# A change to a kernel

A Trainium2 kernel in raw Bass. Each change is traced through the code before it is run; then its result is given, and at the end why.

## The inputs

From the reference program:

~~~python
D_MODEL = 1024
BATCH = 1
SEQ = 1024
DEPTH = 1
EPS = 1e-6
RWKV_HEADS = 8
RWKV_HEAD_DIM = 64
D_RWKV = RWKV_HEADS * RWKV_HEAD_DIM
DECAY_LORA = 64
AAA_LORA = 64
GATE_LORA = 128
LN_X_EPS = 64e-5
MLA_HEADS = 8
QK_NOPE_DIM = 64
QK_ROPE_DIM = 32
QK_HEAD_DIM = QK_NOPE_DIM + QK_ROPE_DIM
V_HEAD_DIM = 64
D_MLA = MLA_HEADS * V_HEAD_DIM
Q_LORA = 256
KV_LORA = 128
ROPE_THETA = 10000.0
Q_BLOCK = 128
RWKV_COLS = 3 * D_RWKV + DECAY_LORA + AAA_LORA + GATE_LORA
MLA_COLS = Q_LORA + KV_LORA + QK_ROPE_DIM
N_BRANCHES = 2
D_IN = RWKV_COLS + MLA_COLS + N_BRANCHES * D_MODEL
D_BRANCH = 512
N_GROUPS = 4
EXPERTS_PER_GROUP = 8
N_EXPERTS = N_GROUPS * EXPERTS_PER_GROUP
TOP_K = 2
D_EXPERT = 256
kernel_name = "hybrid_rwkv7_mla_hmoe_adaln_block"
~~~

The reference program's inputs, by name, type and shape:

~~~text
x: float32 [1, 1024, 1024]
c: float32 [1, 1024]
positions: int32 [1, 1024]
w_ada: float32 [1, 1024, 6144]
b_ada: float32 [1, 6144]
g_norm_mix: float32 [1, 1024]
w_in: float32 [1, 1024, 4256]
mu_shift: float32 [1, 1792]
w0: float32 [1, 512]
w_decay_up: float32 [1, 64, 512]
a0: float32 [1, 512]
w_a_up: float32 [1, 64, 512]
w_g_up: float32 [1, 128, 512]
k_k: float32 [1, 512]
k_a: float32 [1, 512]
r_k: float32 [1, 8, 64]
ln_x_w: float32 [1, 512]
ln_x_b: float32 [1, 512]
g_q_a: float32 [1, 256]
w_uq: float32 [1, 256, 768]
g_kv_a: float32 [1, 128]
w_ukv: float32 [1, 128, 1024]
q_norm: float32 [1, 96]
k_norm: float32 [1, 96]
w_branch: float32 [1, 2, 512, 1024]
w_out: float32 [1, 1024, 1024]
g_norm_ffn: float32 [1, 1024]
w_router_group: float32 [1, 1024, 4]
b_router_group: float32 [1, 4]
w_router_expert: float32 [1, 1024, 32]
b_router_expert: float32 [1, 32]
w_e_gate: float32 [1, 32, 1024, 256]
w_e_up: float32 [1, 32, 1024, 256]
w_e_down: float32 [1, 32, 256, 1024]
~~~

## The kernel

This version passes the check below. Parts that the changes do not touch are left out, as marked.

~~~python
import math
from contextlib import ExitStack, contextmanager
import numpy as np
import concourse.bass as bass
from concourse import mybir
P = 128
D = 1024
SEQ = 1024
KD = D // P
NT = SEQ // P
EPS = 1e-6
HEADS = 8
N = 64
D_RWKV = HEADS * N
CT = D_RWKV // P
# ... lines 16 to 20 left out
QKD = 96
# ... lines 22 to 27 left out
SURE = 2 * SEQ // P
CHUNK = 64
# ... lines 30 to 37 left out
AX = mybir.AxisListType
# ... lines 39 to 107 left out
    for _ in range(3):
# ... lines 109 to 120 left out
def build(nc, x, c, w_ada, b_ada, g_norm_mix, g_norm_ffn, w_decay_up, w_a_up, w_g_up, g_q_a, w_uq, g_kv_a,
# ... lines 122 to 130 left out
    y_dram = nc.dram_tensor("expert_rows", (NBLK * P, D), f32, kind="Internal").ap()
    ctx = ExitStack()
    with ctx:
        def sb(st, name, shape, dt=f32):
            return st.enter_context(nc.sbuf_tensor(name, shape, dt))
# ... lines 136 to 145 left out
        def sem(st, name):
            taken.append(st.enter_context(nc.semaphore(name)))
            return taken[-1]
        def sems(st, *names):
            return [sem(st, n) for n in names]
# ... lines 151 to 158 left out
                    def _(pool):
                        for s_ in taken:
                            pool.sem_clear(s_)
                taken.clear()
        ps = ctx.enter_context(nc.psum_tensor("ps", [P, 8, 512], f32))
# ... lines 164 to 169 left out
        YTM = sb(ctx, "YTM", [P, CT, SEQ])
# ... lines 171 to 180 left out
        def C(name):
            a, b = CONST[name]
            return cst[:, a:b]
# ... lines 184 to 240 left out
                def _(sp):
                    sp.dma_start(ccol[:], c[0].rearrange("(p k) -> p k", k=KD)).then_inc(c_in, 16)
                    for b in range(CH):
                        sp.dma_start(wbuf[:, b], w_ada_v[:, :, b * 512:(b + 1) * 512]).then_inc(w_in_s[b], 16)
                    for dst, src in ((brow, b_ada[:, 0:2 * D]), (gmix, g_norm_mix)):
                        sp.dma_start(dst[:], src.broadcast_to(list(dst.shape))).then_inc(b_in, 16)
                    sp.dma_start(cst[:], consts).then_inc(const_in, 16)
                    sp.dma_start(pc[:], pcol).then_inc(const_in, 16)
                    sp.wait_ge(const_in, 32)
                @block.scalar
                def _(act):
                    act.wait_ge(c_in, 16)
                    nc.scalar.activation(csig[:], ccol[:], ACT.Sigmoid).then_inc(c_sig, 1)
                @block.vector
                def _(dve):
                    link = Chain(dve, dch)
                    dve.wait_ge(c_sig, 1)
                    link(nc.vector.tensor_tensor(csig[:], csig[:], ccol[:], ALU.mult))
                    nc.vector.tensor_copy(crep[:], csig[:].unsqueeze(2).broadcast_to([P, KD, P])).then_inc(c_rep, 1)
                    dve.wait_ge(b_in, 32)
                    for b in range(CH):
                        dve.wait_ge(mod_mm, b + 1)
                        cols = slice(b * 512, (b + 1) * 512)
                        nc.vector.tensor_tensor(mod[:, cols], ps[:, b], brow[:, cols], ALU.add).then_inc(mod_ev, 1)
                    dve.wait_ge(mod_ev, CH)
                    nc.vector.scalar_tensor_tensor(SC_M, SC_M, 1.0, gmix[:], ALU.add, ALU.mult).then_inc(dch, 1)
                @block.tensor
                def _(pe):
                    pe.wait_ge(c_rep, 1)
                    for b in range(CH):
                        pe.wait_ge(w_in_s[b], 16)
                        for k in range(KD):
                            m = nc.tensor.matmul(ps[:, b], crep[:, k], wbuf[:, b, k],
                                                 start=(k == 0), stop=(k == KD - 1))
                        m.then_inc(mod_mm, 1)
# ... lines 276 to 283 left out
        with phase() as st:
# ... lines 285 to 304 left out
            with nc.Block() as block:
# ... lines 306 to 435 left out
                def _(pe):
# ... lines 437 to 461 left out
                    def column_tile(b):
                        for n in range(2):
                            at = slice(n * 512, (n + 1) * 512)
# ... lines 465 to 485 left out
        with phase() as st:
# ... lines 487 to 497 left out
            with nc.Block() as block:
                @block.sync
                def _(sp):
                    sp.dma_start(wup[0:64], w_decay_up[0]).then_inc(up_in, 16)
                    sp.dma_start(wup[64:128], w_a_up[0]).then_inc(up_in, 16)
                    sp.dma_start(sel[:], norm_sel).then_inc(sel_in, 16)
                    sp.wait_ge(up_in, 32)
                    sp.wait_ge(sel_in, 16)
                @block.gpsimd
                def _(pool):
                    nc.gpsimd.memset(lw_pad[:, CT * SEQ:], 0.0)
                @block.scalar
                def _(act):
# ... lines 511 to 516 left out
                    for c_ in range(CT):
                        act.wait_ge(up_mm, 2 * c_ + 1)
                        nc.scalar.activation(lw[:, c_], ps[:, 0:2].rearrange("p a n -> p (a n)"), ACT.Sigmoid,
                                             bias=PC("w0", c_)).then_inc(dec, 1)
                        act.wait_ge(up_mm, 2 * c_ + 2)
                        nc.scalar.activation(aa[:, c_], ps[:, 2:4].rearrange("p a n -> p (a n)"), ACT.Sigmoid,
                                             bias=PC("a0", c_)).then_inc(a_done, 1)
# ... lines 524 to 576 left out
        with phase() as st:
# ... lines 578 to 593 left out
            S = sb(st, "S", [P, 2, CT, N])
# ... lines 595 to 620 left out
            with nc.Block() as block:
                @block.gpsimd
                def _(pool):
# ... lines 624 to 632 left out
                    for j in range(NT):
# ... lines 634 to 643 left out
                        for ch in range(2):
                            end = ex[:, 0, :, (ch + 1) * CHUNK - 1:(ch + 1) * CHUNK]
# ... lines 646 to 670 left out
                def _(act):
                    def exponentials():
                        nc.scalar.activation(ex[:, 2:4], ex[:, 2:4], ACT.Exp, scale=DECAY).then_inc(sm["ex"], 1)
                        nc.scalar.activation(ex[:, 0], cum[:], ACT.Exp, scale=DECAY).then_inc(sm["ex"], 1)
                        nc.scalar.activation(ex[:, 1], cum[:], ACT.Exp, scale=-DECAY).then_inc(sm["ex"], 1)
                    act.wait_ge(sm["pre"], 2)
                    exponentials()
                    for j in range(NT):
# ... lines 679 to 681 left out
                        nc.scalar.activation(tok[:].rearrange("p a c n -> p (a c n)"),
                                             ps[:, 1:4].rearrange("p a n -> p (a n)"), ACT.Copy).then_inc(sm["tok"], 1)
# ... lines 684 to 704 left out
                        for c_ in range(2):
# ... lines 706 to 708 left out
                            nc.scalar.activation(S[:, 1 - c_].rearrange("p c n -> p (c n)"), ps[:, 6 + c_, 0:CT * N],
                                                 ACT.Copy).then_inc(sm["st_ev"], 1)
                @block.vector
                def _(dve):
# ... lines 713 to 722 left out
                    def exponents(before):
                        nc.vector.tensor_tensor(ex[:, 2], cum[:], before, ALU.subtract).then_inc(sm["pre"], 1)
                        end = chunks(cum[:])[:, :, CHUNK - 1:CHUNK]
# ... lines 726 to 730 left out
                    for j in range(NT):
# ... lines 732 to 750 left out
                        for g in range(2):
                            for hp in range(2):
                                wait("pair", 2 * g + hp + 1)
# ... lines 754 to 787 left out
                def _(pe):
                    pe.wait_ge(init, 1 + CT)
                    pe.sem_inc(over, 1)
                    for j in range(NT):
# ... lines 792 to 795 left out
                                m = nc.tensor.transpose(ps[:, bank, c_ * P:(c_ + 1) * P], src[:, c_], C("ident"))
# ... lines 797 to 810 left out
                        for c_ in range(CT):
# ... lines 812 to 814 left out
                            for i, src in enumerate((bd, kd)):
                                for hp in range(2):
                                    half = slice(64 * hp, 64 * hp + 64)
                                    for rows in CHROWS:
                                        at = (c_ % 2) * 4 * CHUNK + i * 2 * CHUNK
# ... lines 820 to 823 left out
                                    if c_ % 2 and i:
                                        m.then_inc(sm["pair"], 1)
# ... lines 826 to 876 left out
                        for h in range(HEADS):
                            c_, half = head(h)
                            at = slice(c_ * N, (c_ + 1) * N)
# ... lines 880 to 885 left out
                        for c_ in range(CT):
                            at = slice(c_ * N, (c_ + 1) * N)
                            for ch, rows in enumerate(CHROWS):
                                for h in (2 * c_, 2 * c_ + 1):
                                    half = head(h)[1]
                                    nc.tensor.matmul(ps[half, 4 + ch, at], wu[rows, h, 0], tok_rows(0, h)[rows],
                                                     start=True, stop=True)
                            for ch, rows in enumerate(CHROWS):
                                for h in (2 * c_, 2 * c_ + 1):
                                    half = head(h)[1]
                                    nc.tensor.matmul(ps[half, 6 + ch, at], tok_rows(0, h)[rows], wu[rows, h, 1],
                                                     start=(c_ == 0), stop=False, skip_group_check=True)
                            for ch, rows in enumerate(CHROWS):
                                for h in (2 * c_, 2 * c_ + 1):
                                    half = head(h)[1]
# ... lines 901 to 903 left out
                        for c_ in range(CT):
                            for ch, rows in enumerate(CHROWS):
                                for h in (2 * c_, 2 * c_ + 1):
                                    half = head(h)[1]
# ... lines 908 to 912 left out
                        for ch in range(2):
                            if ch == 1:
                                wait("st_ev", 1)
                            for h in range(HEADS):
                                c_, half = head(h)
# ... lines 918 to 924 left out
                            for h in range(HEADS):
                                c_, half = head(h)
# ... lines 927 to 935 left out
        with phase() as st:
# ... lines 937 to 946 left out
            wg_in, cent, sq_s, var_s, root, yn, tr, gm, aff, fin, y_out, dch = sems(
# ... lines 948 to 950 left out
            with nc.Block() as block:
                @block.sync
                def _(sp):
                    sp.dma_start(wg[:], w_g_up[0]).then_inc(wg_in, 16)
                    rows2.load_bias(sp)
                    rows4.load_bias(sp)
                    for j in range(2):
                        sp.dma_start(gffn[QUARTERS[j]], g_norm_ffn[:, j * 512:(j + 1) * 512].broadcast_to([32, 512]))\
                          .then_inc(rows4.b_in, 16)
                    rows2.load(sp)
                    rows4.load(sp)
                    sp.wait_ge(fin, 2 * NT)
                    sp.dma_start(yr_dram, yT[:].rearrange("p c s -> p (c s)")).then_inc(y_out, 16)
                    rows2.store(sp, 1)
                    rows4.store(sp, 2)
                    sp.wait_ge(y_out, 16)
                @block.vector
                def _(dve):
                    link = Chain(dve, dch)
                    for t in range(NT):
# ... lines 971 to 976 left out
                        if t:
                            dve.wait_ge(sq_s, t)
                            nc.vector.tensor_reduce(var[:, (t - 1) * HEADS:t * HEADS], by_head(sq[:, (t - 1) % 2]),
                                                    AX.X, ALU.add).then_inc(var_s, 1)
                    dve.wait_ge(sq_s, NT)
                    nc.vector.tensor_reduce(var[:, (NT - 1) * HEADS:], by_head(sq[:, (NT - 1) % 2]),
                                            AX.X, ALU.add).then_inc(var_s, 1)
                    dve.wait_ge(var_s, NT)
                    nc.vector.tensor_scalar(var[:], var[:], 1.0 / N, LN_EPS, ALU.mult, ALU.add).then_inc(var_s, 1)
# ... lines 986 to 1006 left out
                    dve.wait_ge(rows4.done, 1)
                    nc.vector.scalar_tensor_tensor(rows4.row[0:64], rows4.row[0:64], 1.0, gffn[:], ALU.add, ALU.mult)\
                      .then_inc(rows4.done, 1)
                @block.gpsimd
                def _(pool):
                    rows2.replicate(nc.gpsimd)
                    rows4.replicate(nc.gpsimd)
                @block.scalar
                def _(act):
# ... lines 1016 to 1022 left out
                    for t in range(NT):
# ... lines 1024 to 1026 left out
                        for c_ in range(CT):
                            nc.scalar.activation(part[:, t % 2, c_], ps[:, t % 2, c_ * P:(c_ + 1) * P], ACT.Identity,
                                                 scale=PC("ln_w", c_), bias=PC("ln_b", c_)).then_inc(aff, 1)
                @block.tensor
                def _(pe):
# ... lines 1032 to 1034 left out
                    for t in range(NT):
# ... lines 1036 to 1039 left out
                        for c_ in range(CT):
                            m = nc.tensor.transpose(ps[:, t % 2, c_ * P:(c_ + 1) * P], yc[:, t, c_ * P:(c_ + 1) * P],
                                                    C("ident"))
# ... lines 1043 to 1059 left out
        QK, QB = 2 * HEADS, 3
        with ExitStack() as st5:
            qkT = sb(st5, "qkT", [P, QK, SEQ])
            vv = sb(st5, "vv", [P, NT, HEADS, N])
            with phase() as st:
                zm = sb(st, "zm5", [P, NT, MLA_COLS])
                wuq = sb(st, "wuq", [P, 2, HEADS * QKD])
                wukv = sb(st, "wukv", [P, HEADS * P])
                g_lat = sb(st, "g_lat", [P, Q_LORA + KV_LORA])
                g_row = sb(st, "g_row", [P, 2, QKD])
                gain = sb(st, "gain", [P, QK, QKD])
# ... lines 1071 to 1079 left out
                qk = sb(st, "qk", [P, QB, QK, QKD])
                sqk = sb(st, "sqk", [P, QK, QKD])
# ... lines 1082 to 1084 left out
                z_in, z_out, m_in, w_in5, lat, root, dch, ang_s, trig_s, zn_s, trl, trl_ev, up, q_ev, v_ev, k_ev, pe_ev, sq_s, \
                    ssn_s, nroot, nrm, gained, roped, trq, trq_a, trq_d, gain_s = sems(
                        st, "z_in", "z_out", "m_in", "w_in5", "lat", "root5", "dch5", "ang_s", "trig_s", "zn_s", "trl", "trl_ev", "up5",
                        "q_ev", "v_ev", "k_ev", "pe_ev", "sq_s5", "ssn_s", "nroot", "nrm", "gained", "roped", "trq",
                        "trq_a", "trq_d", "gain_s")
                with nc.Block() as block:
                    @block.sync
                    def _(sp):
                        sp.dma_start(zm[:].rearrange("p t n -> p (t n)"), zm_dram).then_inc(m_in, 16)
                        sp.dma_start(posi[:], pos).then_inc(m_in, 16)
                        sp.dma_start(g_row[:].rearrange("p a n -> p (a n)"),
                                     qk_gain.broadcast_to([P, 2 * QKD])).then_inc(m_in, 16)
                        sp.dma_start(g_lat[:, 0:Q_LORA], g_q_a.broadcast_to([P, Q_LORA])).then_inc(m_in, 16)
                        sp.dma_start(g_lat[:, Q_LORA:], g_kv_a.broadcast_to([P, KV_LORA])).then_inc(m_in, 16)
                        sp.dma_start(wuq[:], w_uq[0].rearrange("(k p) n -> p k n", p=P)).then_inc(w_in5, 16)
                        sp.dma_start(wukv[:], w_ukv[0]).then_inc(w_in5, 16)
                        sp.wait_ge(z_in, 1)
                        free = y_dram[SURE * P:].rearrange("(a b p) d -> a p b d", p=P, b=8)
                        for a_ in range(free.shape[0]):
                            sp.dma_start(free[a_], zrow[:].unsqueeze(1).broadcast_to([P, 8, D])).then_inc(z_out, 16)
                        sp.wait_ge(z_out, 16 * free.shape[0])
                    @block.gpsimd
                    def _(pool):
# ... lines 1108 to 1116 stand in the diff
                                pool.wait_ge(trq, 4 * (t - QB + 1))
                            nc.gpsimd.tensor_copy(
                                qk[:, t % QB, HEADS:, N:QKD],
                                zm[:, t, Q_LORA + KV_LORA:].unsqueeze(1).broadcast_to([P, HEADS, ROPE])).then_inc(pe_ev, 1)
                        rope_keys(0)
                        for t in range(NT):
                            if t + 1 < NT:
                                rope_keys(t + 1)
                            pool.wait_ge(nrm, t + 1)
                            nc.gpsimd.tensor_tensor(qk[:, t % QB], qk[:, t % QB], gain[:], ALU.mult)\
                              .then_inc(gained, 1)
                    @block.scalar
                    def _(act):
                        act.wait_ge(m_in, 80)
                        n = 0
                        for t in range(NT):
                            for i, (a, b) in enumerate(((0, Q_LORA), (Q_LORA, Q_LORA + KV_LORA))):
# ... lines 1134 to 1136 left out
                                nc.scalar.activation(junk[:, 0:b - a], zm[:, t, a:b], ACT.Square,
                                                     accum_out=sl[:, i, t:t + 1]).then_inc(lat, 1)
# ... lines 1139 to 1143 left out
                        def latents_out(t):
                            act.wait_ge(trl, t + 1)
                            nc.scalar.activation(znT[:, t % 2].rearrange("p a n -> p (a n)"), ps[:, t % 2, 0:3 * P],
                                                 ACT.Copy).then_inc(trl_ev, 1)
                        def queries_out(t):
# ... lines 1149 to 1151 left out
                            nc.scalar.activation(qk[:, t % QB, 0:HEADS].rearrange("p (a h) n -> p a (h n)", a=2),
                                                 ps[:, 2:4, 0:4 * QKD], ACT.Copy).then_inc(q_ev, 1)
# ... lines 1154 to 1159 left out
                        def values_out(t):
                            kv = ps[:, 4:6].rearrange("p a n -> p (a n)").rearrange("p (h n) -> p h n", n=P)
                            nc.scalar.activation(vv[:, t], kv[:, :, N:P], ACT.Copy).then_inc(v_ev, 1)
# ... lines 1163 to 1170 left out
                        for t in range(NT):
# ... lines 1172 to 1177 left out
                            for g in (0, 2):
                                act.wait_ge(trq, 4 * t + g + 1)
                                nc.scalar.activation(qkT[0:QKD, 4 * g:4 * g + 4, t * P:(t + 1) * P],
                                                     ps[0:QKD, 6 + g % 2].rearrange("p (h n) -> p h n", h=4), ACT.Copy)\
                                   .then_inc(trq_a, 1)
                    @block.vector
                    def _(dve):
# ... lines 1185 to 1189 left out
                        link(nc.vector.tensor_tensor(ang[:], posf[:].unsqueeze(2).broadcast_to([P, NT, 16]),
# ... lines 1191 to 1217 left out
                        def keys_out(t):
# ... lines 1219 to 1222 left out
                            nc.vector.tensor_copy(qk[:, t % QB, HEADS:, 0:N], kv[:, :, 0:N]).then_inc(k_ev, 1)
                        def mean_squares(t):
                            dve.wait_ge(sq_s, t + 1)
                            nc.vector.tensor_reduce(ssn[:, t], sqk[:], AX.X, ALU.add).then_inc(ssn_s, 1)
# ... lines 1227 to 1238 left out
                        for t in range(NT):
                            b = t % QB
                            dve.wait_ge(nroot, t + 1)
                            link(nc.vector.reciprocal(ssn[:, t], ssn[:, t]))
                            nc.vector.tensor_tensor(qk[:, b], qk[:, b],
                                                    ssn[:, t].unsqueeze(2).broadcast_to([P, QK, QKD]), ALU.mult)\
# ... lines 1245 to 1256 left out
                            for i in range(2):
                                tri = trig[:, i, t].unsqueeze(1).broadcast_to([P, QK, 16])
                                for j in range(2):
                                    link(nc.vector.tensor_tensor(rot[:, i, j], qk[:, b, :, N + 16 * j:N + 16 * j + 16],
                                                                 tri, ALU.mult))
                            nc.vector.tensor_tensor(qk[:, b, :, N:N + 16], rot[:, 1, 0], rot[:, 0, 1],
                                                    ALU.subtract).then_inc(roped, 1)
                            nc.vector.tensor_tensor(qk[:, b, :, N + 16:QKD], rot[:, 1, 1], rot[:, 0, 0],
# ... lines 1265 to 1270 left out
                    def _(pe):
                        pe.wait_ge(w_in5, 32)
                        def latent_transposes(t):
# ... lines 1274 to 1276 left out
                            for i in range(3):
                                m = nc.tensor.transpose(ps[:, t % 2, i * P:(i + 1) * P],
                                                        zn[:, t % 2, i * P:(i + 1) * P], C("ident"))
                            m.then_inc(trl, 1)
                        def up_projections(t):
# ... lines 1282 to 1286 left out
                            for i in range(2):
                                for k in range(2):
                                    nc.tensor.matmul(ps[:, 2 + i, 0:4 * QKD], znT[:, t % 2, k],
                                                     wuq[:, k, i * 4 * QKD:(i + 1) * 4 * QKD],
# ... lines 1291 to 1295 left out
                        for t in range(2):
                            latent_transposes(t)
                            up_projections(t)
                        for t in range(NT):
                            if t + 2 < NT:
                                latent_transposes(t + 2)
                                up_projections(t + 2)
                            pe.wait_ge(roped, 2 * t + 2)
                            for g in range(4):
                                done = trq_d if g % 2 else trq_a
                                if 2 * t + g // 2:
                                    pe.wait_ge(done, 2 * t + g // 2)
                                for i in range(4):
                                    m = nc.tensor.transpose(ps[0:QKD, 6 + g % 2, i * P:(i + 1) * P],
                                                            qk[:, t % QB, 4 * g + i], C("ident"))
# ... lines 1311 to 1327 stand in the diff
                        gate_weights(sp, 0, 0)
                        for j in range(KD // PIECE):
                            rows = slice(PIECE * j, PIECE * (j + 1))
                            sp.dma_start(hraw[:, 1, rows], h_pieces[:, rows]).then_inc(h_in7[j], 16)
# ... lines 1332 to 1441 stand in the diff
        with phase() as st:
            M = alias("M", [P, 2, KD, SEQ])
            G = sb(st, "G", [P, 2, KD, SEQ])
            hs = alias("hs", [P, 2, KD, SEQ])
            sb(st, "hraw_place", [P, 2, KD, SEQ])
            wh = alias("wh7", [P, 2, 1024])
            gt = sb(st, "gt7", [P, 2, 1024])[:, 0]
            wl = alias("wl7", [P, 2, 1024])
            sb(st, "wraw7_place", [P, 2, 1024])
            hh, hl = hs[:, 0], hs[:, 1]
            yl, yh = yr[:, 0:CT], yr[:, CT:2 * CT]
            ml, mh = M[:, 0], M[:, 1]
            vh = hs[:, 0, 0:CT]
            wo_l = hs[:, 1]
            def wo_h(k):
                return hs[:, 0, (k + CT) % KD]
            y_in, wo_in, gt_in, x_in7, w_hi, w_lo, h_hi, h_lo, y_hi, y_lo, v_hi, v_lo, g_mm, g_ev, b_mm, mer, m_add, \
                m_hi, m_lo, wo_hi, wo_lo, o_mm, o_ev, o_add = sems(
# ... lines 1460 to 1466 left out
            with nc.Block() as block:
                @block.sync
                def _(sp):
# ... lines 1470 to 1487 left out
                    sp.dma_start(gt, mod_dram[:, 2 * D:3 * D].broadcast_to([P, D])).then_inc(gt_in, 16)
                @block.tensor
                def _(pe):
                    def gate_tile(i, br, first):
                        pe.wait_ge(w_lo, 2 * i + (br + 1))
                        if not first:
                            pe.wait_ge(g_ev, 2 * i + (br - 1))
                        for k in range(KD):
                            if first and br == 0 and k % PIECE == 0:
                                pe.wait_ge(h_lo, k // PIECE + 1)
                            cols = slice(k * P, (k + 1) * P)
                            for n in range(2):
                                at = slice(n * 512, (n + 1) * 512)
                                m = three(ps[:, 4 * br + n], (wh[:, br, cols], wl[:, br, cols]),
                                          (hh[:, k, at], hl[:, k, at]), k, KD)
# ... lines 1503 to 1508 left out
                    def branch_tile(i, b, first):
                        pe.wait_ge(w_lo, 2 * i + (b + 1 + N_GATES))
                        for br, mov in enumerate(((yh, yl), (vh, v_lo7))):
                            if first:
# ... lines 1513 to 1517 left out
                            for n in range(2):
                                at = slice(n * 512, (n + 1) * 512)
# ... lines 1520 to 1530 left out
                    for t in range(NT):
                        if t >= 4:
                            pe.wait_ge(o_ev, t - 3)
                        rows = slice(t * P, (t + 1) * P)
                        for k in range(KD):
# ... lines 1536 to 1538 left out
                            for n in range(2):
                                at = slice(n * 512, (n + 1) * 512)
# ... lines 1541 to 1544 left out
                def _(act):
# ... lines 1546 to 1565 left out
                    for br in range(2):
                        gate(KD - 1, br)
                        if br:
                            high_part(vh, YTM[:]).then_inc(v_hi, 1)
# ... lines 1570 to 1589 left out
                def _(dve):
# ... lines 1591 to 1607 left out
                    low_part(v_lo7[:], YTM[:], vh).then_inc(v_lo, 1)
# ... lines 1609 to 1640 left out
                    for t in range(NT):
# ... lines 1642 to 1645 left out
                        nc.vector.tensor_tensor(tmp, flat(ps[:, 2 * (t % 4):2 * (t % 4) + 2]),
                                                gt, ALU.mult).then_inc(o_ev, 1)
                        dve.wait_ge(o_ev, t + 1)
                        nc.vector.tensor_tensor(x1[:, t], x1[:, t], tmp, ALU.add).then_inc(o_add, 1)
        with phase() as st:
# ... lines 1651 to 1666 left out
            both = sb(st, "both", [P, NT, NE])
# ... lines 1668 to 1674 left out
            mods, ssq, msq, root, h2_s, h2_mid, tr, tr_ev, lmm, lg_s, dch, ge, gx, mm8, z_s, plc, tb_s, x1_out = sems(
# ... lines 1676 to 1679 left out
            with nc.Block() as block:
                @block.sync
                def _(sp):
                    sp.dma_start(scf[:], mod_dram[:, 4 * D:5 * D].broadcast_to([P, D])).then_inc(mods, 16)
                    sp.dma_start(shf[:], mod_dram[:, 3 * D:4 * D].broadcast_to([P, D])).then_inc(mods, 16)
                    sp.dma_start(wr[:], w_router).then_inc(mods, 16)
                    sp.dma_start(br_[:], b_router.broadcast_to([P, NG + NE])).then_inc(mods, 16)
                    sp.dma_start(tok_i[:], tokens).then_inc(mods, 16)
                    sp.dma_start(x1_dram, x1[:].rearrange("p t d -> p (t d)")).then_inc(x1_out, 16)
                    for t in range(NT):
                        sp.wait_ge(h2_s, t + 1)
                        sp.dma_start(h2_v[t], h2[:, t % 3]).then_inc(h2_out[t % 3], 16)
                    sp.wait_ge(x1_out, 16)
                    for b in range(3):
                        sp.wait_ge(h2_out[b], 16 * len(range(b, NT, 3)))
                @block.gpsimd
                def _(pool):
                    nc.gpsimd.memset(zero_i[:], 0).then_inc(z_s, 1)
                    pool.wait_ge(z_s, 1)
                    pool.dma_start(slot_dram.rearrange("(p b) a -> p (b a)", p=P), zero_i[:]).then_inc(scattered, 16)
                    pool.wait_ge(scattered, 16)
                    pool.wait_ge(mods, 80)
                    pool.wait_ge(plc, 2)
                    for i in range(2):
                        for t in range(NT):
                            pool.indirect_dma_start(
                                out=slot_dram, in_=tok_i[:, t:t + 1], in_offset=None,
                                out_offset=bass.IndirectOffsetOnAxis(ap=place[:, i, t:t + 1].bitcast(u32), axis=0),
                            ).then_inc(scattered, 16)
                    pool.wait_ge(scattered, 16 + 2 * NT * 16)
                @block.scalar
                def _(act):
                    for t in range(NT):
                        if t:
                            act.wait_ge(ssq, t)
                        nc.scalar.activation(junk[:], x1[:, t], ACT.Square, accum_out=ss[:, t:t + 1]).then_inc(ssq, 1)
                    act.wait_ge(msq, 1)
                    nc.scalar.activation(ss[:], ss[:], ACT.Sqrt).then_inc(root, 1)
                    for t in range(NT):
                        for g in range(2):
# ... lines 1720 to 1722 left out
                            nc.scalar.activation(h2T[:, t % 2, 4 * g:4 * g + 4].rearrange("p a b -> p (a b)"),
                                                 ps[:, 2 * (t % 2) + g], ACT.Copy).then_inc(tr_ev, 1)
                    act.wait_ge(ge, 1)
                    nc.scalar.activation(g1[:], g1[:], ACT.Exp).then_inc(gx, 1)
                    act.wait_ge(ge, 2)
                    nc.scalar.activation(m1[:, 2], m1[:, 2], ACT.Exp).then_inc(gx, 1)
                @block.vector
                def _(dve):
# ... lines 1731 to 1754 left out
                    def wide(ap, n):
# ... lines 1756 to 1764 left out
                    V.tensor_tensor(g1[:], G, wide(gsum[:], NG), ALU.subtract).then_inc(ge, 1)
# ... lines 1766 to 1815 left out
                def _(pe):
# ... lines 1817 to 1839 left out
                    nc.tensor.matmul(ps[:, 6, 0:NT * NE], C("before"), sel, start=True, stop=True)
                    nc.tensor.matmul(ps[:, 7, 0:NT * NE], C("ones"), sel, start=True, stop=True).then_inc(mm8, 1)
        xst.close()
        with phase() as st:
# ... lines 1844 to 1853 left out
            gt_in, xt_s, xt_ev, gmm, sg_s, hid_mid, hid_s, ht, ht_ev, dmm, y_ev, stored, listed = sems(
# ... lines 1855 to 1864 left out
            with nc.Block() as block:
                @block.sync
                def _(sp):
                    sp.dma_start(gt[:], mod_dram[:, 5 * D:6 * D].broadcast_to([P, D])).then_inc(gt_in, 16)
                    n = steps(sp)
                    with sp.Fori(0, n) as i:
                        for b in range(B):
                            e = sp.value_load(table[0:1, bass.ds(B * i + b, 1)], min_val=0, max_val=NE - 1)
                            one = lambda v: v[bass.ds(e, 1)].rearrange("a p k n -> (a p) k n")
                            m = B * i + b
                            sp.wait_ge(gmm, m + (1 - B + FREE))
                            sp.dma_start(gu[:, b, 0], one(wg_v)).then_inc(gu_in[b], 16)
                            sp.dma_start(gu[:, b, 1], one(wu_v)).then_inc(gu_in[b], 16)
                            sp.wait_ge(dmm, 2 * m + (2 - 2 * B + FREE))
                            sp.dma_start(dn[:, b], one(wd_v)).then_inc(dn_in[b], 16)
# ... lines 1880 to 1907 left out
                                last = nc.tensor.transpose(ps[:, g, j * P:(j + 1) * P], rows[:, 4 * g + j], C("ident"))
# ... lines 1909 to 1915 left out
                            last = nc.tensor.transpose(ps[:, 4, k * P:(k + 1) * P], hrows[:, k], C("ident"))
# ... lines 1917 to 2037 left out
                def _(pool):
                    for t in range(NT):
                        for i in range(2):
                            pool.indirect_dma_start(
                                out=rows[:, 2 * t + i], out_offset=None, in_=y_dram,
                                in_offset=bass.IndirectOffsetOnAxis(ap=place[:, i, t:t + 1].bitcast(u32), axis=0))\
                                .then_inc(r_in[2 * t + i], 16)
                @block.vector
                def _(dve):
                    for t in range(NT):
                        dve.wait_ge(x1_in[t], 16)
                        for i in range(2):
                            dve.wait_ge(r_in[2 * t + i], 16)
                            if i:
                                dve.wait_ge(acc, 2 * t + 1)
                            nc.vector.scalar_tensor_tensor(x1[:, t], rows[:, 2 * t + i], top[:, i, t:t + 1], x1[:, t],
                                                           ALU.mult, ALU.add).then_inc(acc, 1)
                @block.sync
                def _(sp):
                    for t in range(NT):
                        sp.dma_start(x1[:, t], x1_v[:, t]).then_inc(x1_in[t], 16)
                    for t in range(NT):
                        sp.wait_ge(acc, 2 * t + 2)
                        sp.dma_start(out_v[t], x1[:, t]).then_inc(o_out, 16)
                    sp.wait_ge(o_out, 16 * NT)
# ... lines 2063 to 2074 left out
~~~

## The check

Each version is built for the chip and then run in the instruction-level simulator with its race detector on. The run must end, and the outputs must be finite and agree with the reference within bounds. A version can fail by a data race, a semaphore race, a deadlock, NaN or inf, wrong values, a read of memory that it has not written, or a refusal by the build. The simulator fills memory that was never written with NaN and refuses most reads of bytes that still belong to an earlier tile.

## Change 1, to the kernel above

~~~diff
--- before.py
+++ after.py
@@ -1108,9 +1108,9 @@
                         nc.gpsimd.memset(zrow[:], 0.0).then_inc(z_in, 1)
                         pool.wait_ge(m_in, 80)
                         for i in range(2):
-                            nc.gpsimd.tensor_copy(gain[:, i * HEADS:(i + 1) * HEADS],
-                                                  g_row[:, i].unsqueeze(1).broadcast_to([P, HEADS, QKD]))\
-                              .then_inc(gain_s, 1)
+                            nc.gpsimd.tensor_scalar(gain[:, i * HEADS:(i + 1) * HEADS],
+                                                    g_row[:, i].unsqueeze(1).broadcast_to([P, HEADS, QKD]),
+                                                    1.0 if i else QKD ** -0.5, None, ALU.mult).then_inc(gain_s, 1)
                         pool.wait_ge(gain_s, 2)
                         def rope_keys(t):
                             if t >= QB:
@@ -1311,17 +1311,37 @@
                                 m.then_inc(trq, 1)
             with phase() as st:
                 prob = sb(st, "prob", [P, 2, SEQ])
-                pT = sb(st, "pT", [P, 2, NT, P])
-                orow = sb(st, "orow", [P, NT, D_RWKV])
+                pT = sb(st, "pT", [P, 4, NT, P])
+                ob = sb(st, "ob", [P, 2, 2 * P])
+                rbc = sb(st, "rbc", [P, 2, 2, N])
+                identr = sb(st, "identr", [P, P], f32r)
+                causalr = sb(st, "causalr", [P, P], f32r)
                 nmax = sb(st, "nmax", [P, HEADS * NT])
                 rsum = sb(st, "rsum", [P, HEADS * NT])
-                s_mm, mx, nm, e_s, rec, tp, tp_d, tp_a, av, o_ev, tf, tf_ev = sems(
-                    st, "s_mm", "mx", "nm", "e_s", "rec", "tp", "tp_d", "tp_a", "av", "o_ev", "tf", "tf_ev")
-                items = [(h, i) for h in range(HEADS) for i in range(NT)]
-                wide = [n for n, (h, i) in enumerate(items) if i >= 4]
-                SCALE = QKD ** -0.5
-                def wides(n):
-                    return sum(w < n for w in wide)
+                masks, s_mm, nm, e_s, rec, rb, tp_lo, tp_hi, tp_d, tp_a, av, o_ev, o_mul = sems(
+                    st, "masks", "s_mm", "nm", "e_s", "rec", "rb", "tp_lo", "tp_hi", "tp_d", "tp_a", "av", "o_ev", "o_mul")
+                units = []
+                for p in range(HEADS // 2):
+                    two = (2 * p, 2 * p + 1)
+                    for qs in ((7,), (6, 0), (5, 1), (4, 2)):
+                        for h in two:
+                            units.append([(h, i, 0 if i == qs[0] else qs[0] + 1) for i in qs])
+                    units.append([(h, 3, 4 * (h % 2)) for h in two])
+                NU = len(units)
+                first = [sum(len(v) for v in units[:u]) for u in range(NU + 1)]
+                pairs, where = [], {}
+                for u, blocks in enumerate(units):
+                    for j, (h, i, o) in enumerate(blocks):
+                        where[h, i] = (u, o, first[u] + j)
+                        if h % 2:
+                            pairs.append((h // 2, i))
+                ends = [[m for m, (p, i) in enumerate(pairs) if where[2 * p + 1, i][0] == u] for u in range(NU)]
+                index = {pair: m for m, pair in enumerate(pairs)}
+                def users(u):
+                    return max(index[h // 2, i] for h, i, o in units[u])
+                def score(u, i, o):
+                    bank = 2 * (u % 2)
+                    return ps[:, bank:bank + 2].rearrange("p a n -> p (a n)")[:, o * P:(o + i + 1) * P]
                 with nc.Block() as block:
                     @block.sync
                     def _(sp):
@@ -1332,110 +1352,134 @@
                         gate_weights(sp, 0, 1)
                     @block.tensor
                     def _(pe):
-                        def scores(n):
-                            h, i = items[n]
-                            if n >= 2:
-                                pe.wait_ge(e_s, n - 1)
-                            bank = 2 * (n % 2)
-                            q = qkT[0:QKD, h, i * P:(i + 1) * P]
-                            kT_ = qkT[0:QKD, HEADS + h]
-                            for a in range(0, i * P, 512):
-                                w_ = min(512, i * P - a)
-                                nc.tensor.matmul(ps[:, bank + a // 512, 0:w_], q, kT_[:, a:a + w_], start=True, stop=True)
-                            at = (i % 4) * P
-                            o = ps[:, bank + i // 4, at:at + P]
-                            nc.tensor.matmul(o, q, kT_[:, i * P:(i + 1) * P], start=True, stop=False)
-                            nc.tensor.matmul(o, C("ident"), C("causal"), start=False, stop=True).then_inc(s_mm, 1)
-                        def turn(n):
-                            h, i = items[n]
-                            pe.wait_ge(e_s, n + 1)
-                            if n:
-                                pe.wait_ge(tp_d, n)
-                            if wides(n):
-                                pe.wait_ge(tp_a, wides(n))
+                        def scores(u):
+                            if u >= 2:
+                                pe.wait_ge(e_s, first[u - 1])
+                            for h, i, o in units[u]:
+                                q = qkT[0:QKD, h, i * P:(i + 1) * P]
+                                kT_ = qkT[0:QKD, HEADS + h]
+                                at, end = o * P, (o + i) * P
+                                while at < end:
+                                    to = min(end, (at // 512 + 1) * 512)
+                                    nc.tensor.matmul(ps[:, 2 * (u % 2) + at // 512, at % 512:at % 512 + to - at], q,
+                                                     kT_[:, at - o * P:to - o * P], start=True, stop=True)
+                                    at = to
+                                diag = ps[:, 2 * (u % 2) + end // 512, end % 512:end % 512 + P]
+                                nc.tensor.matmul(diag, q, kT_[:, i * P:(i + 1) * P], start=True, stop=False)
+                                nc.tensor.matmul(diag, identr[:], causalr[:], start=False, stop=True).then_inc(s_mm, 1)
+                        def turn(u):
+                            pe.wait_ge(e_s, first[u + 1])
+                            for half, (done, free) in enumerate(((tp_lo, tp_d), (tp_hi, tp_a))):
+                                if u:
+                                    pe.wait_ge(free, u)
+                                for k in range(4):
+                                    at = (4 * half + k) * P
+                                    m = nc.tensor.transpose(ps[:, 4 + half, k * P:(k + 1) * P],
+                                                            prob[:, u % 2, at:at + P], C("ident"))
+                                m.then_inc(done, 1)
+                        def values(m):
+                            p, i = pairs[m]
+                            bank = 6 + m % 2
+                            pe.wait_ge(rb, m + 1)
+                            if m >= 2:
+                                pe.wait_ge(o_ev, m - 1)
+                            nc.tensor.matmul(ps[:, bank, P:2 * P], rbc[:, m % 2].rearrange("p a n -> p (a n)"), C("ident"),
+                                             start=True, stop=True)
+                            pe.wait_ge(tp_d, where[2 * p + 1, i][0] + 1)
+                            pe.wait_ge(tp_a, where[2 * p + 1, i][0] + 1)
                             for k in range(i + 1):
-                                m = nc.tensor.transpose(ps[:, 4 + k // 4, (k % 4) * P:(k % 4 + 1) * P],
-                                                        prob[:, n % 2, k * P:(k + 1) * P], C("ident"))
-                            m.then_inc(tp, 1)
-                        def values(n):
-                            h, i = items[n]
-                            pe.wait_ge(tp_d, n + 1)
-                            if wides(n + 1):
-                                pe.wait_ge(tp_a, wides(n + 1))
-                            if n >= 2:
-                                pe.wait_ge(o_ev, n - 1)
-                            for k in range(i + 1):
-                                m = nc.tensor.matmul(ps[:, 6 + n % 2, 0:N], pT[:, n % 2, k], vv[:, k, h],
-                                                     start=(k == 0), stop=(k == i))
-                            m.then_inc(av, 1)
+                                for hp in range(2):
+                                    u, o, _ = where[2 * p + hp, i]
+                                    j = nc.tensor.matmul(ps[64 * hp:64 * hp + 64, bank, 0:P], vv[:, k, 2 * p + hp],
+                                                         pT[:, u % 4, o + k], start=(k == 0), stop=(k == i))
+                            j.then_inc(av, 1)
+                        pe.wait_ge(masks, 2)
                         scores(0)
-                        for n in range(len(items)):
-                            if n + 1 < len(items):
-                                scores(n + 1)
-                            turn(n)
-                            if n:
-                                values(n - 1)
-                        values(len(items) - 1)
-                        pe.wait_ge(o_ev, len(items))
-                        for t in range(NT):
-                            if t >= 2:
-                                pe.wait_ge(tf_ev, t - 1)
-                            for c_ in range(CT):
-                                m = nc.tensor.transpose(ps[:, t % 2, c_ * P:(c_ + 1) * P],
-                                                        orow[:, t, c_ * P:(c_ + 1) * P], C("ident"))
-                            m.then_inc(tf, 1)
+                        for u in range(NU):
+                            if u + 1 < NU:
+                                scores(u + 1)
+                            turn(u)
+                            if u:
+                                for m in ends[u - 1]:
+                                    values(m)
+                        for m in ends[NU - 1]:
+                            values(m)
+                    @block.gpsimd
+                    def _(pool):
+                        def scaled(m):
+                            p, i = pairs[m]
+                            pool.wait_ge(o_ev, m + 1)
+                            nc.gpsimd.tensor_tensor(YTM[:, p, i * P:(i + 1) * P], ob[:, m % 2, 0:P], ob[:, m % 2, P:],
+                                                    ALU.mult).then_inc(o_mul, 1)
+                        for m in range(len(pairs)):
+                            pool.wait_ge(rec, m + 1)
+                            if m >= 2:
+                                pool.wait_ge(av, m - 1)
+                            nc.gpsimd.tensor_copy(rbc[:, m % 2],
+                                                  rsum[:, 2 * m:2 * m + 2].unsqueeze(2).broadcast_to([P, 2, N]))\
+                              .then_inc(rb, 1)
+                            if m >= 2:
+                                scaled(m - 2)
+                        scaled(len(pairs) - 2)
+                        scaled(len(pairs) - 1)
                     @block.scalar
                     def _(act):
-                        for n, (h, i) in enumerate(items):
-                            act.wait_ge(nm, n + 1)
-                            if n >= 2:
-                                act.wait_ge(tp, n - 1)
-                            bank = 2 * (n % 2)
-                            s_ = ps[:, bank:bank + 2].rearrange("p a n -> p (a n)")[:, 0:(i + 1) * P]
-                            nc.scalar.activation(prob[:, n % 2, 0:(i + 1) * P], s_, ACT.Exp, bias=nmax[:, n:n + 1],
-                                                 scale=SCALE, accum_out=rsum[:, n:n + 1]).then_inc(e_s, 1)
-                            if i >= 4:
-                                act.wait_ge(tp, n + 1)
-                                if n >= 2:
-                                    act.wait_ge(av, n - 1)
-                                nc.scalar.activation(pT[:, n % 2, 4:i + 1].rearrange("p k n -> p (k n)"),
-                                                     ps[:, 5, 0:(i - 3) * P], ACT.Copy).then_inc(tp_a, 1)
+                        def exponentials(u):
+                            if u >= 2:
+                                act.wait_ge(tp_hi, u - 1)
+                            for h, i, o in units[u]:
+                                n = where[h, i][2]
+                                at = 2 * index[h // 2, i] + h % 2
+                                act.wait_ge(nm, first[u + 1])
+                                nc.scalar.activation(prob[:, u % 2, o * P:(o + i + 1) * P], score(u, i, o), ACT.Exp,
+                                                     bias=nmax[:, n:n + 1], accum_out=rsum[:, at:at + 1]).then_inc(e_s, 1)
+                        nc.scalar.activation(identr[:], C("ident"), ACT.Copy).then_inc(masks, 1)
+                        nc.scalar.activation(causalr[:], C("causal"), ACT.Copy).then_inc(masks, 1)
+                        exponentials(0)
+                        for u in range(NU):
+                            act.wait_ge(tp_hi, u + 1)
+                            if u >= 4:
+                                act.wait_ge(av, users(u - 4) + 1)
+                            nc.scalar.activation(pT[:, u % 4, 4:].rearrange("p k n -> p (k n)"), ps[:, 5], ACT.Copy)\
+                               .then_inc(tp_a, 1)
+                            if u + 1 < NU:
+                                exponentials(u + 1)
                     @block.vector
                     def _(dve):
-                        def peak(n):
-                            h, i = items[n]
-                            dve.wait_ge(s_mm, n + 1)
-                            bank = 2 * (n % 2)
-                            s_ = ps[:, bank:bank + 2].rearrange("p a n -> p (a n)")[:, 0:(i + 1) * P]
-                            nc.vector.tensor_reduce(nmax[:, n:n + 1], s_, AX.X, ALU.max).then_inc(mx, 1)
-                            dve.wait_ge(mx, n + 1)
-                            nc.vector.tensor_scalar(nmax[:, n:n + 1], nmax[:, n:n + 1], -SCALE, None, ALU.mult)\
-                              .then_inc(nm, 1)
-                        def out_rows(n):
-                            h, i = items[n]
-                            dve.wait_ge(rec, n + 1)
-                            dve.wait_ge(av, n + 1)
-                            nc.vector.tensor_scalar(orow[:, i, h * N:(h + 1) * N], ps[:, 6 + n % 2, 0:N],
-                                                    rsum[:, n:n + 1], None, ALU.mult).then_inc(o_ev, 1)
-                        peak(0)
-                        for n, (h, i) in enumerate(items):
-                            if n + 1 < len(items):
-                                peak(n + 1)
-                            dve.wait_ge(e_s, n + 1)
-                            nc.vector.reciprocal(rsum[:, n:n + 1], rsum[:, n:n + 1]).then_inc(rec, 1)
-                            dve.wait_ge(tp, n + 1)
-                            if n >= 2:
-                                dve.wait_ge(av, n - 1)
-                            k = min(4, i + 1)
-                            nc.vector.tensor_copy(pT[:, n % 2, 0:k].rearrange("p k n -> p (k n)"), ps[:, 4, 0:k * P])\
+                        def peaks(u):
+                            for h, i, o in units[u]:
+                                n = where[h, i][2]
+                                dve.wait_ge(s_mm, first[u + 1])
+                                nc.vector.tensor_reduce(nmax[:, n:n + 1], score(u, i, o), AX.X, ALU.max, negate=True)\
+                                  .then_inc(nm, 1)
+                        def turned(u):
+                            dve.wait_ge(tp_lo, u + 1)
+                            if u >= 4:
+                                dve.wait_ge(av, users(u - 4) + 1)
+                            nc.vector.tensor_copy(pT[:, u % 4, 0:4].rearrange("p k n -> p (k n)"), ps[:, 4])\
                               .then_inc(tp_d, 1)
-                            if n:
-                                out_rows(n - 1)
-                        out_rows(len(items) - 1)
-                        for t in range(NT):
-                            dve.wait_ge(tf, t + 1)
-                            nc.vector.tensor_copy(YTM[:, :, t * P:(t + 1) * P],
-                                                  ps[:, t % 2].rearrange("p (c n) -> p c n", c=CT)).then_inc(tf_ev, 1)
+                        def reciprocals(m):
+                            p, i = pairs[m]
+                            dve.wait_ge(e_s, where[2 * p + 1, i][2] + 1)
+                            nc.vector.reciprocal(rsum[:, 2 * m:2 * m + 2], rsum[:, 2 * m:2 * m + 2]).then_inc(rec, 1)
+                        def out_rows(m):
+                            dve.wait_ge(av, m + 1)
+                            if m >= 2:
+                                dve.wait_ge(o_mul, m - 1)
+                            nc.vector.tensor_copy(ob[:, m % 2], ps[:, 6 + m % 2, 0:2 * P]).then_inc(o_ev, 1)
+                        peaks(0)
+                        for u in range(NU):
+                            if u + 1 < NU:
+                                peaks(u + 1)
+                            turned(u)
+                            for m in ends[u]:
+                                reciprocals(m)
+                            if u >= 2:
+                                for m in ends[u - 2]:
+                                    out_rows(m)
+                        for u in (NU - 2, NU - 1):
+                            for m in ends[u]:
+                                out_rows(m)
         xst = ctx.enter_context(ExitStack())
         yr = alias("yr7", [P, NT, D])
         x1 = sb(xst, "x1", [P, NT, D])
~~~

### Trace

**1. Hunks in order.**
- Pool, first block: `gain` is filled by `tensor_scalar`, with factor `QKD ** -0.5` for i=0 (queries) and 1.0 for i=1 (keys).
- Buffers: `pT` goes from 2 to 4 slots, `orow` goes, and `ob`, `rbc`, `identr`, `causalr` come. Semaphores are renamed and added.
- Tables: `units`, `first`, `pairs`, `where`, `ends`, `users`, `score`.
- PE: scores in banks 0-3 by unit, transposes in 4 and 5, values and a reciprocal transpose in 6 and 7; the last transpose pass goes.
- Pool is new in this block: it writes `rbc` and `YTM`.
- ACT: masks, exponentials, and a copy of bank 5.
- DVE: `negate=True` peaks, copy of bank 4, reciprocals, `ob`.

**2. Scale.** Before, the exponent was SCALE·s − SCALE·max. Now `gain[:, 0:HEADS]` carries the factor. Pool multiplies by it after `nrm`, so normalisation cannot remove it, and the rotation that follows is linear. The exponential drops `scale` and the bias is −max. The mask is added unscaled, which makes it larger in effect. Does `negate=True` negate the result or the input? The Trainium skill does not say; read as the result, it replaces the removed multiply exactly. `gain_s` still counts 2.

**3. Tables.** For p=0: u0=(0,7), u1=(1,7), u2=(0,6),(0,0)@7, u3 likewise for head 1, u4 and u5 = 5 @0 and 1 @6, u6 and u7 = 4 @0 and 2 @5, u8 = (0,3)@0 and (1,3)@4. Every unit fills exactly 8 blocks, so whole-bank reads meet only written data. NU=36; `first` runs 0,1,2,4,6,8,10,12,14,16. Pairs: m0=7, m1=6, m2=0, m3=5, m4=1, m5=4, m6=2, m7=3. Ends: u1:[0], u3:[1,2], u5:[3,4], u7:[5,6], u8:[7]. There are 32 pairs. The `nmax` index is `first[u]+j`; the `rsum` index is 2m+h%2, at most 63 of 64.

**4. Score matmuls.** Unit (6,0): `at` 0→512→768, diagonal at bank+1 column 256; block 0 has `at=end=896`, so only a diagonal. Unit (5,1): 768→896, diagonal at 896. Unit (4,2): 0→512, diagonal at column 0 of bank+1; then 640→896. No piece crosses a bank. Each diagonal group opens with `start=True` and is followed at once by its mask matmul, so no other start clears its bits in between. Earlier columns lose bits but keep data, as the skill's PSUM page states for the zero region.

**5. Mask operands.** `identr` and `causalr` are both f32r, written by ACT copies, and PE does `pe.wait_ge(masks, 2)` before `scores(0)`. An identity times the mask reproduces the mask to rounding. The definition of `f32r` is in lines not printed; the diff adds none.

**6. Reuse of banks 0-3 and `prob`.** `scores(u)` waits `e_s >= first[u-1]`: for u=2 that is 1, for u=9 that is 14, meaning all exponentials of u−2. Peaks wait `s_mm >= first[u+1]` and exponentials wait `nm >= first[u+1]`, so DVE has left both banks of the unit before ACT reads them; there is no DVE/ACT overlap in one bank. `prob[u%2]` is rewritten after `tp_hi >= u-1`, the last transpose of u−2; matmuls complete in program order by the TensorE page.

**7. Banks 4, 5 and `pT`.** `turn(u)` waits `tp_d >= u` before bank 4 and `tp_a >= u` before bank 5. DVE copies only 4, ACT only 5. A slot of `pT` is rewritten after `av >= users(u-4)+1`: u=4 needs av 1, u=6 needs 3, u=8 needs users(4)+1=5, u=12 needs users(8)+1=8. Pairs finish in index order, so the maximum suffices. `values` waits `tp_d` and `tp_a` for the odd head's unit, and the even head's unit is that one or the one before.

**8. Banks 6 and 7.** Does the reciprocal matmul or the second head clear a running sum? The reciprocal group writes columns P:2P with start and stop before the sums begin. Then k=0 starts partitions 0-63 and k=0 starts partitions 64-127: different quadrants, whose zero regions are separate. The interleaved k loops therefore both accumulate, and columns P:2P keep their data. Output [64, P] = vvᵀ·pT puts d on partitions 64·hp+d and queries on columns, the layout that the removed transposes gave `YTM[:, h//2]`. `rbc` transposed gives 1/sum at the same (head, d) partition and query column, so the product is right.

**9. `rbc`, `ob`, `rsum`.** Pool rewrites `rbc[:, m%2]` after `av >= m-1`, and that pair's last matmul follows its `rbc` matmul. `out_rows(m)` waits `av >= m+1` and `o_mul >= m-1`, so `ob` was consumed two pairs ago. `values(m)` waits `o_ev >= m-1` for the bank. `reciprocals(m)` waits e_s for the odd head, which comes after the even one. Pool touches only SBUF (`ob`, `rbc`, `rsum`, `YTM`), and reads nothing it wrote itself.

**10. Deadlock, by hand.** u=2: PE does scores(3), turn(2), values(0), needing rb 1 from DVE's reciprocal at u=1. u=3: DVE does reciprocals 1 and 2, then out_rows(0). Pool m=2 needs av 1, present, then scaled(0) needs o_ev 1, present. u=4: values(1), values(2) need rb 3 and o_ev 1. u=8: values(5), values(6) need o_ev 4 and 5, given by out_rows(3), (4) at DVE u=7, whose o_mul 2 and 3 come from Pool m=3 and m=4.

The tight place is u=9: values(7) needs o_ev 6, that is out_rows(5) in DVE's u=9, behind peaks(10) and turned(9). PE issued scores(10) and turn(9) before values(7), so DVE gets there; turned(9) needs av 5, and out_rows(5) needs av 6 from u=8. rb 8 needs rec 8 (DVE u=8), av 6 and scaled(4), all earlier. No cycle.

The end: u=35 runs values(29), (30) with o_ev 28 and 29 from DVE u=34. values(31) needs o_ev 30 from the tail out_rows(29), with o_mul 28 from Pool m=29. out_rows(31) needs o_mul 30, scaled(29) at m=31. Pool finishes with scaled(30), (31).

**11. Space and endings.** `orow` frees 16 KiB per partition; `pT` adds 8, `ob` 2, `rbc` 1, the masks 1: net 4 KiB less. The last `o_mul` increments have no waiter inside the block. The clearing code sits in the phase exit, partly left out; the removed final `tf_ev` increments were likewise unwaited, but the ordering itself is in unprinted lines.

**12. Weighing.** No ordering or index fault was found. What remains is the builder (f32r mixed into an fp32 group, the `negate` keyword) and two open groups in one bank. The riskiest new access is the pair of interleaved sums in bank `6 + m % 2`, closed by `ps[64 * hp:64 * hp + 64, bank, 0:P]`, which keeps them in separate quadrants. A pass is forecast; a build refusal or wrong values would be the alternatives.

Verdict before the run: it passes the check (chance of passing: 79 in 100).

### Result

The version passed the check. It also gave the right result on a Trainium2 chip.

## Why change 1 passed

A near version failed with a data race:

~~~text
PsumBankConflict: PSUM bank conflict (core 0): DVE READ(ps) and the earlier PE WRITE(ps) both use PSUM bank 1, partitions 0-31, and nothing orders them: the earlier instruction is PE instruction #4974 and engine DVE is only synchronized with PE instructions through #4972.
Prior Instruction I-7832 :  PE Matmult out=[dt.float32@ps_set+896:[[4096, 128], [1, 128]]] in=[dt.float32r@causalr_set:[[128, 128], [1, 128]], dt.float32r@identr_set:[[128, 128], [1, 128]]] start_tensor_calc=False stop_tensor_calc=True tile_size=(128, 128) tile_position=(0, 0)  update:S[s_mm]++1
[cut]
~~~

From that version to this one:

~~~diff
--- before.py
+++ after.py
@@ -1431,5 +1431,5 @@
                                 n = where[h, i][2]
                                 at = 2 * index[h // 2, i] + h % 2
-                                act.wait_ge(nm, n + 1)
+                                act.wait_ge(nm, first[u + 1])
                                 nc.scalar.activation(prob[:, u % 2, o * P:(o + i + 1) * P], score(u, i, o), ACT.Exp,
                                                      bias=nmax[:, n:n + 1], accum_out=rsum[:, at:at + 1]).then_inc(e_s, 1)
@@ -1450,5 +1450,5 @@
                             for h, i, o in units[u]:
                                 n = where[h, i][2]
-                                dve.wait_ge(s_mm, n + 1)
+                                dve.wait_ge(s_mm, first[u + 1])
                                 nc.vector.tensor_reduce(nmax[:, n:n + 1], score(u, i, o), AX.X, ALU.max, negate=True)\
                                   .then_inc(nm, 1)
~~~

The tightest place is a unit that packs two score blocks into one bank pair. In unit 2, block (0,6) covers columns 0-895 of banks 0-1, and (0,0) sits at `o = 7`, bank 1 column 384. Both blocks use bank 1.

PE finishes block (0,6), increments `s_mm`, then issues two more matmuls for (0,0): the diagonal and the mask. With `dve.wait_ge(s_mm, n + 1)`, DVE may reduce (0,6) while those still write bank 1. The message fits. The mask matmul, `identr` by `causalr`, writes `ps_set+896`, which is bank 1 column 384; it is PE #4974, and DVE is ordered only through #4972. A gap of two instructions fits a (6, 0) unit, likely unit 2; the message does not name the unit.

`dve.wait_ge(s_mm, first[u + 1])` makes DVE wait for both blocks, 4 for unit 2. `act.wait_ge(nm, first[u + 1])` does the same between DVE's reductions and ACT's exponentials; ACT's conflict under `n + 1` is likely, not run.

The deciding rule is on the skill's PSUM page, and the message reports one case of it, a PE write against a DVE read: two engines must not use one bank and 32-partition quadrant at once, even at disjoint columns, reads against reads included.

The trace in hindsight. Step 6 decided it: "Peaks wait `s_mm >= first[u+1]` and exponentials wait `nm >= first[u+1]`". It draws the conclusion for DVE against ACT; the same quoted wait also covers PE against DVE, the pair in the message. 

Step 2's `negate` reading was open; the right result, on the chip too, supports negating the maximum. Step 5's unprinted `f32r` appears in the message as `dt.float32r`, and the pass settles that the build accepts it. Step 12's doubt about two open groups in one bank is settled for this kernel by the simulator pass and the chip result. Step 11's semaphore clearing rested on left-out lines; the check found no fault there.

To carry over. When a change packs several score blocks into one PSUM bank pair, check that each reader on another engine waits for every block sharing its banks, not only the block whose columns it reads.
